# A change to a kernel

A Trainium2 kernel in Tile. Each change is traced through the code before it is run; then its result is given, and at the end why.

## The inputs

From the reference program:

~~~python
D_MODEL = 1024
BATCH = 1
SEQ = 1024
DEPTH = 1
M_HEADS = 4
M_HEAD_DIM = D_MODEL // M_HEADS
M_WIDTH = M_HEADS * M_HEAD_DIM
M_CONV = 4
M_CHUNK = 128
R_HEAD_DIM = 64
R_WIDTH = D_MODEL
R_HEADS = R_WIDTH // R_HEAD_DIM
R_DECAY_RANK = 64
R_AAA_RANK = 64
R_GATE_RANK = 128
R_GN_EPS = 64e-5
D_FF = 128 * ((8 * D_MODEL // 3 + 127) // 128)
LN_EPS = 1e-5
ALPHA = (2 * DEPTH) ** 0.25
BETA = (8 * DEPTH) ** -0.25
R_COLS = 3 * R_WIDTH + R_DECAY_RANK + R_AAA_RANK + R_GATE_RANK
W_IN_SPLITS = (M_WIDTH, M_WIDTH, M_WIDTH, M_WIDTH, M_HEADS, M_HEADS, R_COLS, D_MODEL, D_MODEL)
W_IN_COLS = 4 * M_WIDTH + 2 * M_HEADS + R_COLS + 2 * D_MODEL
R_SPLITS = (R_WIDTH, R_WIDTH, R_WIDTH, R_DECAY_RANK, R_AAA_RANK, R_GATE_RANK)
kernel_name = 'hybrid_mlstm_rwkv7_macaron_deepnorm'
_first_inputs = setup_inputs
_narrow_inputs = setup_inputs
~~~

The reference program's inputs, by name, type and shape:

~~~text
x: float32 [1, 1024, 1024]
ffn1_w_gate: float32 [1, 1024, 2816]
ffn1_w_up: float32 [1, 1024, 2816]
ffn1_w_down: float32 [1, 2816, 1024]
ln1_g: float32 [1, 1024]
ln1_b: float32 [1, 1024]
w_in: float32 [1, 1024, 9480]
m_conv_w: float32 [1, 4, 2048]
m_conv_b: float32 [1, 2048]
m_i_bias: float32 [1, 4]
m_f_bias: float32 [1, 4]
m_norm_g: float32 [1, 1024]
r_mu: float32 [1, 3328]
r_w0: float32 [1, 1024]
r_w2: float32 [1, 64, 1024]
r_a0: float32 [1, 1024]
r_a2: float32 [1, 64, 1024]
r_g2: float32 [1, 128, 1024]
r_k_k: float32 [1, 1024]
r_k_a: float32 [1, 1024]
r_r_k: float32 [1, 16, 64]
r_gn_g: float32 [1, 1024]
r_gn_b: float32 [1, 1024]
w_branch_a: float32 [1, 1024, 1024]
w_branch_b: float32 [1, 1024, 1024]
w_out: float32 [1, 1024, 1024]
ln2_g: float32 [1, 1024]
ln2_b: float32 [1, 1024]
ffn2_w_gate: float32 [1, 1024, 2816]
ffn2_w_up: float32 [1, 1024, 2816]
ffn2_w_down: float32 [1, 2816, 1024]
ln3_g: float32 [1, 1024]
ln3_b: float32 [1, 1024]
~~~

## The kernel

This version passes the check below. Parts that the changes do not touch are left out, as marked.

~~~python
import math
from contextlib import ExitStack, contextmanager
import concourse.bass as bass
import concourse.tile as tile
from concourse import mybir
from concourse.masks import make_identity
F32 = mybir.dt.float32
F32R = mybir.dt.float32r
I32 = mybir.dt.int32
AF = mybir.ActivationFunctionType
ALU = mybir.AluOpType
AX = mybir.AxisListType
PSUM = bass.MemoryType.PSUM
P = 128
T = 1024
D = 1024
NK = D // P
DFF = 2816
NF = DFF // P
ALPHA = 2.0 ** 0.25
LN_EPS = 1e-5
DECAY = math.exp(-0.5)
ALL = slice(None)
LOW = 100000
MAGIC = float(0x5F3759DF)
class Net:
    def __init__(self, ctx, tc, ins, out):
        self.ctx, self.tc, self.nc, self.I, self.out = ctx, tc, tc.nc, ins, out
        tp = lambda **kw: ctx.enter_context(tc.tile_pool(**kw))
        self.cp = tp(name="cp", bufs=1)
        self.gp = {}
        self.sp = self.rp = self.ep = self.wp = None
        self.pp = tp(name="pp", bufs=1, space=PSUM)
        self.dp = tp(name="dp", bufs=1, space=bass.MemoryType.DRAM)
        self.n = 0
    def nm(self, s):
# ... lines 37 to 43 stand in the diff
    def shared(self, name, tags):
        with self.pool(name) as p:
            self.gp.update((t, p) for t in tags)
# ... lines 47 to 53 stand in the diff
            yield
    def s(self, tag, shape, dt=F32, bufs=2):
        if tag in self.GLOBAL:
            return self.gp[tag].tile(shape, dt, tag=tag, bufs=self.GLOBAL[tag], name=self.nm(tag))
        return self.sp.tile(shape, dt, tag=tag, bufs=bufs, name=self.nm(tag))
    def unit(self, shape=(P, T), dt=F32, tag="u"):
        return self.s(tag, list(shape), dt, bufs=self.UB)
    def half(self, shape=(P, 512), tag="v"):
        return self.s(tag, list(shape), bufs={"v": self.VB, "h": 6, "pj": 4, "vv": 2, "bv": 3}[tag])
    def low(self):
        return self.tc.high_priority(offset=-LOW)
    def high(self, n):
        return self.tc.high_priority(offset=n)
    @contextmanager
    def phase(self, name, UB=1, VB=2, MT="v", side=None):
        self.UB, self.VB, self.MT = UB, VB, MT
        with self.pool(name, side) as self.sp:
            yield
    def ps(self, tag, shape=(P, 512)):
        return self.pp.tile(list(shape), F32, tag=tag, bufs={"a": 1, "g": 2, "b": 2, "c": 2, "d": 1}[tag],
                            name=self.nm("ps" + tag))
    def consts(self):
        nc = self.nc
        self.ident = self.cp.tile([P, P], F32, name="ident")
        make_identity(nc, self.ident)
    def consts2(self):
        nc = self.nc
# ... lines 81 to 85 left out
        self.same = self.cp.tile([P, P], F32R, name="same")
# ... lines 87 to 90 left out
        for e in range(2):
            for sl in range(2):
                strict = sl == 1 - e
                for half in range(2):
                    r = self.smask[64 * half:64 * half + 64, e, 64 * sl:64 * sl + 64]
                    nc.gpsimd.affine_select(r, r, pattern=[[1, 64]], compare_op=ALU.is_gt if strict else ALU.is_ge,
                                            fill=0.0, base=0, channel_multiplier=-1)
    def split(self, src, hi, lo, hi_eng="act", lo_eng="pool"):
        nc = self.nc
        if hi_eng == "act":
            nc.scalar.copy(hi, src)
        else:
            nc.vector.tensor_copy(hi, src)
        eng = nc.gpsimd if lo_eng == "pool" else nc.vector
        eng.tensor_tensor(lo, src, hi.bitcast(F32), op=ALU.subtract)
    def load_w(self, w, c0, k0=0, nk=NK, cols=P, lo_eng="pool", alt=""):
        hl = [self.s("w" + alt, [P, nk, cols], F32R) for _ in range(2)]
        n = 512 // cols
        for k in range(0, nk, n):
            raw = self.s("raw" + alt, [P, n, cols])
            r0 = (k0 + k) * P
            self.nc.sync.dma_start(raw, w[r0:r0 + n * P, c0:c0 + cols].rearrange("(k p) c -> p k c", p=P))
            self.split(raw, *self.cut(hl, ALL, slice(k, k + n)), lo_eng=lo_eng)
        return hl
    def mm3(self, out, a, b, first, last, more=False):
        for i, (u, v) in enumerate(((0, 0), (0, 1), (1, 0))):
            self.nc.tensor.matmul(out, a[u], b[v], start=first and i == 0, stop=last and i == 2, skip_group_check=more)
    @staticmethod
    def cut(pair, *idx):
        return tuple(t[idx] for t in pair)
    def rsqrt(self, v, y, shape, neg=False):
        nc = self.nc
        t = self.s("rst", list(shape), bufs=4)
        nc.vector.tensor_scalar(y.bitcast(I32), v.bitcast(I32), -0.5, MAGIC, op0=ALU.mult, op1=ALU.add)
        for _ in range(3):
# ... lines 126 to 128 left out
    def to_T(self, nat, tt, xT, banks="ad"):
        nc = self.nc
        for q in range(NK // 4):
            pt = self.ps(banks[q])
            for j in range(4):
                k = 4 * q + j
                nc.tensor.transpose(pt[:, j * P:(j + 1) * P], nat[:, k * P:(k + 1) * P], self.ident)
            hi, lo = (t[:, 4 * q:4 * q + 4, tt % 4 * P:(tt % 4 + 1) * P] for t in xT[tt // 4])
            p3 = pt.rearrange("p (k t) -> p k t", t=P)
            nc.scalar.copy(hi, p3)
            nc.vector.tensor_tensor(lo, p3, hi.bitcast(F32), op=ALU.subtract)
    def new_xT(self):
        return [self.s("xT", [P, NK, 512], F32R) for _ in range(2)]
    def x_at(self, xT, k, t0, n):
        h, o = t0 // 512, t0 % 512
        return tuple(t[:, k, o:o + n] for t in xT[h])
    def bcast_row(self, v, tag):
        t = self.s(tag, [P, D], bufs=1)
        self.nc.sync.dma_start(t, v[0:1, :].to_broadcast([P, D]))
        return t
    def big(self, pool):
        return pool.tile([P, NK, 512], F32R, tag=self.nm("xq"), bufs=1, name=self.nm("xq"))
    @staticmethod
    def halves(hl):
        return [tuple(t[:, 4 * c:4 * c + 4] for t in hl) for c in range(2)]
    def put(self, cmb, p, t, bank):
        nc = self.nc
        pt = self.ps(bank)
        for k in range(4):
            nc.tensor.transpose(pt[:, k * P:(k + 1) * P], t[:, k * P:(k + 1) * P], self.ident)
        hi, lo = (c[:, :, p * P:(p + 1) * P] for c in cmb)
# ... lines 160 to 178 stand in the diff
    def raws(self, pre, f, k0, names=("gate", "up")):
        out = []
        for n in names:
            raw = self.ring("rw")
            self.nc.sync.dma_start(raw.rearrange("p (k c) -> p k c", c=P),
                                   self.I[f"{pre}_w_{n}"][0][k0 * 512:(k0 + 1) * 512, f * P:(f + 1) * P]
                                   .rearrange("(k p) c -> p k c", p=P))
            out.append(raw)
        return out
    def cut_w(self, t):
        hl = self.ring("wr"), self.ring("wr")
        self.split(t, *hl)
        return [x.rearrange("p (k c) -> p k c", c=P) for x in hl]
    def weights(self, b11, b12, b21, b22):
        sub = lambda o, a, b: self.nc.vector.tensor_tensor(o, a, b, op=ALU.subtract)
        t1, t2, t3, t4 = (self.ring("tw") for _ in range(4))
        out = {}
        out[0] = self.cut_w(b11)
        sub(t1, b12, b11)
        sub(t2, b22, t1)
        out[2] = self.cut_w(t2)
        out[1] = self.cut_w(b21)
        sub(t3, b22, b12)
        out[3] = self.cut_w(t3)
        out[4] = self.cut_w(t1)
        sub(t4, b21, t2)
        out[5] = self.cut_w(t4)
        out[6] = self.cut_w(b22)
        return out
    def gate_up(self, cmb, f, ws, hD, c0=0, c1=512):
        nc = self.nc
        cs = slice(c0, c1)
        add = lambda o, a, b: nc.vector.tensor_tensor(o, a[:, cs], b, op=ALU.add)
        pr = lambda ps, i, first: self.prod(ps, ws[i], cmb[i], first, cs)
        p1, sg0, u2, u3, up1, sg1, up0 = (self.ring("e", c1 - c0) for _ in range(7))
        X, Y, Z = self.ps("g"), self.ps("b"), self.ps("c")
# ... lines 215 to 222 stand in the diff
        add(u2, Y, p1)
        pr(X, 1, False)
        nc.scalar.activation(sg0, X[:, cs], AF.Silu)
        pr(Y, 3, False)
        add(u3, Y, p1)
        pr(Z, 4, True)
        add(up1, Z, u3)
        pr(Y, 5, False)
        add(sg1, Y, p1)
        nc.scalar.activation(sg1, sg1, AF.Silu)
        nc.vector.scalar_tensor_tensor(up1, sg1, 0.5, up1, op0=ALU.mult, op1=ALU.mult)
        store(1, up1)
        pr(Z, 6, False)
        add(up0, Z, u2)
        nc.vector.scalar_tensor_tensor(up0, sg0, 0.5, up0, op0=ALU.mult, op1=ALU.mult)
# ... lines 238 to 304 stand in the diff
                    nc.vector.scalar_tensor_tensor(yd, yd, ALPHA, acc[j][c], op0=ALU.mult, op1=ALU.add)
                if t0 == 6:
# ... lines 307 to 331 stand in the diff
            self.mv = self.s("lnmv", [P, 2, 2], bufs=2)
        st = self.s("lnst", [P, 2, 6], bufs=2)
        for i in range(2):
            nc.vector.bn_stats(st[:, i], y[tt][:, i * 512:(i + 1) * 512])
        nc.vector.bn_aggr(self.mv[:, tt % 2], st)
        nb = self.s("lnn", [P, 1], bufs=2)
        nc.vector.tensor_scalar(nb, self.mv[:, tt % 2, 0:1], -1.0, None, op0=ALU.mult)
        nc.scalar.activation(y[tt], y[tt], AF.Identity, bias=nb)
        nc.vector.tensor_tensor(y[tt], y[tt], gb, op=ALU.mult)
        if tt % 2 == 0:
            return
        v = self.s("lnv", [P, 2], bufs=2)
        r = self.s("lnr", [P, 2], bufs=2)
        nc.vector.tensor_scalar(v, self.mv[:, :, 1], 1.0, LN_EPS, op0=ALU.mult, op1=ALU.add)
        self.rsqrt(v, r, (P, 2))
        for i in range(2):
            t = y[tt - 1 + i]
            nc.vector.scalar_tensor_tensor(t, t, r[:, i:i + 1], bb, op0=ALU.mult, op1=ALU.add)
            then(tt - 1 + i)
    def vectors(self):
        nc, I = self.nc, self.I
        spec = [("r_mu", 26), ("r_a0", 8), ("r_w0", 8), ("r_k_k", 8), ("r_k_a", 8), ("r_r_k", 8), ("r_gn_g", 8), ("r_gn_b", 8),
                ("m_conv_b", 16), ("m_norm_g", 8), ("m_conv_w", 64)]
        self.V = {}
        cols = []
        cur, used, start = None, 0, 0
        for name, n in spec:
            if cur is None or used + n > P:
                cur = [len(cols), 0, []]
                cols.append(cur)
                used = 0
            cur[2].append((name, n, used))
            used += n
            cur[1] = used
        for gi, used, items in cols:
            nat = self.s("vnat", [P, P], bufs=1)
            for name, n, o in items:
                src = I[name][0]
                if name == "m_conv_w":
                    src = src.rearrange("j (k p) -> (j k) p", p=P)
                elif name == "r_r_k":
                    src = src.rearrange("(k a) p -> k (a p)", a=2)
                else:
                    src = src.rearrange("(k p) -> k p", p=P)
                nc.sync.dma_start(nat[o:o + n, :], src)
# ... lines 377 to 389 left out
    def proj_many(self, xT, items, w=None, alts=None, halves=(0, 1), ps=None, lo_eng="pool"):
        w = self.I["w_in"][0] if w is None else w
        alts = alts or [""] * len(items)
        ws = [self.load_w(w, c0, lo_eng=lo_eng, alt=alt) for (c0, _), alt in zip(items, alts)]
        for hh in halves:
            for wt, alt, (_, evict) in zip(ws, alts, items):
                p = self.ps(ps or ("g" if alt else "a"))
                for k in range(NK):
                    self.mm3(p, self.cut(wt, ALL, k), self.x_at(xT, k, hh * 512, 512), k == 0, k == NK - 1)
                evict(hh, p)
    def shifted(self, c0, mi, tag="v"):
# ... lines 401 to 404 left out
        def evict(hh, p):
            s = self.half(tag=tag)
# ... lines 407 to 412 left out
            outs.append(s)
        return (c0, evict), outs
    R0 = 4104
    def rwkv_small(self, x1T):
# ... lines 417 to 427 left out
        self.gdD, self.wadD = self.dram("gdD", P), self.dram("wadD", 2 * P)
        i0, wa = self.shifted(self.R0 + 3072, 24)
        i1, gd = self.shifted(self.R0 + 3200, 25)
        self.proj_many(x1T, [i0, i1], alts=["", "f"])
        for hh in range(2):
            sl = slice(hh * 512, hh * 512 + 512)
            nc.scalar.activation(wa[hh][0:64], wa[hh][0:64], AF.Tanh)
            hi, lo = (self.s("v", [P, 512], F32R, bufs=self.VB) for _ in range(2))
            self.split(wa[hh], hi, lo, lo_eng="dve")
            for i, (t, r) in enumerate(((hi, 0), (lo, 0), (lo, 64), (hi, 64))):
                nc.sync.dma_start(self.wadD[64 * i:64 * i + 64, sl], t[r:r + 64].bitcast(F32))
            nc.scalar.activation(gd[hh], gd[hh], AF.Sigmoid)
            nc.sync.dma_start(self.gdD[:, sl], gd[hh])
    def rwkv_prep(self, x1T, p):
        nc, I, V = self.nc, self.I, self.V
        csl = slice(p * P, (p + 1) * P)
        raw = self.half([P, 4, P])
        for i, w in enumerate((I["r_w2"], I["r_a2"])):
            for j in range(2):
                nc.sync.dma_start(raw[64 * j:64 * j + 64, i], w[0][:, csl])
        wah = self.s("wah", [P, 2, P], F32R, bufs=1)
        wal = self.wal
        nc.vector.tensor_copy(wah, raw[:, 0:2])
        for i in range(2):
            r = slice(64 * i, 64 * i + 64)
            nc.vector.tensor_tensor(wal[r, i], raw[r, i], wah[r, i].bitcast(F32), op=ALU.subtract)
        o = dict(p=p, wah=wah, wal=wal)
        def proj(j):
            it, outs = self.shifted(self.R0 + 1024 * j + p * P, 8 * j + p, "vv" if j == 2 else "pj")
            self.proj_many(x1T, [it])
# ... lines 458 to 461 left out
    def rwkv_half(self, o, hh):
        nc, V, v = self.nc, self.V, self.half
# ... lines 464 to 472 left out
        sl = slice(hh * 512, hh * 512 + 512)
        AR = self.s("AR", [P, 4, 256], bufs=3)
# ... lines 475 to 493 left out
        wad = [self.s("v", [P, 512], F32R, bufs=self.VB) for _ in range(2)]
        for i in range(2):
            nc.gpsimd.dma_start(wad[i], self.wadD[i * P:(i + 1) * P, sl])
# ... lines 497 to 505 left out
        for c in (slice(j * P, j * P + P) for j in range(4)):
# ... lines 507 to 510 left out
        A = other(AR)
        nc.vector.tensor_tensor(A[:, :, :, 1:], c4(nkn)[:, :, :, 1:], c4(Pd)[:, :, :, :63], op=ALU.mult)
        nc.gpsimd.tensor_scalar(A[:, :, :, 0:1], c4(nkn)[:, :, :, 0:1], 1.0, None, op0=ALU.mult)
# ... lines 514 to 523 left out
        hi, lo = (self.s("v", [P, 512], F32R, bufs=self.VB) for _ in range(2))
        self.split(t1, hi, lo, lo_eng="dve")
        pq = self.ps("b")
        nc.tensor.matmul(pq, self.same, hi, start=True, stop=False)
        nc.tensor.matmul(pq, self.same, lo, start=False, stop=True)
        bv = self.half(tag="bv")
        nc.vector.tensor_tensor(bv, pq, o["V"][hh], op=ALU.mult)
        return dict(u=2 * p + hh, p=p, hh=hh, AR=AR, BK=BK, PC=PC, bv=bv, vv=o["V"][hh])
    def rwkv_scores(self, o):
        nc = self.nc
        AR, BK = o["AR"], o["BK"]
        SC = o["SC"] = self.s("SC", [P, 2, 4, 2, P], bufs=2)
        for i in range(2):
            pts = [self.ps("b"), self.ps("b")]
            for j in range(4):
                n2, e = 2 * i + j // 2, j % 2
                for h in range(2):
                    hs = slice(64 * h, 64 * h + 64)
                    nc.tensor.matmul(pts[h][:, j * P:(j + 1) * P], BK[hs, n2, e * P:(e + 1) * P],
                                     AR[hs, n2, e * P:(e + 1) * P], start=True, stop=True)
# ... lines 544 to 548 left out
        LD, XD = (self.dp.tile([32, 32, 32], F32, tag=t_, bufs=3, name=self.nm(t_)) for t_ in ("LD", "XD"))
        for q in range(4):
            e = 1 - q // 2
            src = SC[32 * q:32 * q + 32, e, :, :, 32 * q:32 * q + 32]
            nc.sync.dma_start(LD[8 * q:8 * q + 8].rearrange("m s t -> s m t"), src.rearrange("s n h t -> s (n h) t"))
# ... lines 554 to 557 left out
        for g in range(4):
            gs = slice(32 * g, 32 * g + 32)
# ... lines 560 to 563 left out
        for s in range(31):
            J, n = s // 4 + 1, 31 - s
            row = L0[:, s:s + 1, s + 1:] if s < 16 else L1[:, s - 16:s - 15, s - 15:]
            if J <= 2:
                for j in range(J):
                    xs = X[:, j, s + 1:]
                    nc.vector.scalar_tensor_tensor(xs, row[:, 0], X[:, j, s:s + 1], xs, op0=ALU.mult, op1=ALU.add)
                continue
            tv = tmp[:, :J * n].rearrange("p (c t) -> p c t", t=n)
            nc.vector.tensor_tensor(tv, row.to_broadcast([P, J, n]),
# ... lines 574 to 585 left out
    def rwkv_inverse(self, o):
        nc = self.nc
        SC, XD = o["SC"], o["XD"]
# ... lines 589 to 602 left out
        for e in range(2):
            hs = slice(64 * (1 - e), 64 * (1 - e) + 64)
            nc.vector.transpose(XN[hs], x4(e)[hs, :, 0:32])
        YB = XN
        pt = self.ps("b", (P, 8, 64))
        for e in range(2):
            q0 = 2 * (1 - e)
            r0, r1 = slice(32 * q0, 32 * q0 + 32), slice(32 * q0 + 32, 32 * q0 + 64)
# ... lines 611 to 615 left out
        for e in range(2):
            q0 = 2 * (1 - e)
            r0, r1 = slice(32 * q0, 32 * q0 + 32), slice(32 * q0 + 32, 32 * q0 + 64)
# ... lines 619 to 621 left out
    def rwkv_chain(self, o):
        nc = self.nc
        AR, SC, BN, UV, XT, PC = (o[k] for k in ("AR", "SC", "BN", "UV", "XT", "PC"))
        H = [slice(0, 64), slice(64, 128)]
# ... lines 626 to 654 left out
    def rwkv_out(self, o):
        nc = self.nc
        SC, UV, AR = (o[k] for k in ("SC", "UV", "AR"))
        Y = o["Y"] = AR[:, :, 0:P].rearrange("p n (h v) -> p n h v", v=64)
        H = [slice(0, 64), slice(64, 128)]
        py = self.ps("b", (P, 4, 2, 64))
# ... lines 661 to 667 left out
    def rwkv_post(self, o):
        nc, V = self.nc, self.V
        p, hh, Y = (o[k] for k in ("p", "hh", "Y"))
        g2 = self.s("g2", [P, P], bufs=1)
        nc.sync.dma_start(g2, self.I["r_g2"][0][:, p * P:(p + 1) * P])
        sl = slice(hh * 512, hh * 512 + 512)
# ... lines 674 to 697 left out
        gd = self.half()
        nc.sync.dma_start(gd, self.gdD[:, sl])
        nc.tensor.matmul(pg, g2, gd, start=True, stop=True)
        nc.vector.scalar_tensor_tensor(z, z, V["r_gn_b"][:, p:p + 1], pg, op0=ALU.add, op1=ALU.mult)
        nc.scalar.dma_start(self.yrD[p * P:(p + 1) * P, sl], z)
    def dram(self, name, rows, cols=T):
        return self.dp.tile([rows, cols], F32, tag=name, name=name)
    def conv_proj(self, x1T, i):
# ... lines 706 to 718 left out
        self.proj_many(x1T, [(i * P, evict)], alts=["f"])
    def raw_proj(self, x1T, c0, dst):
# ... lines 721 to 725 left out
        self.proj_many(x1T, [(c0, evict)], alts=["f"])
    def v_proj(self, x1T, h):
        nc = self.nc
        ws = [self.load_w(self.I["w_in"][0], 2048 + 256 * h, k0=4 * j, nk=4, cols=256, alt="f") for j in range(2)]
        for q in range(2):
            ps = [self.ps("g", (P, 2, 256)) for _ in range(2)]
            for j in range(2):
                for i in range(4):
                    for k in range(4):
                        self.mm3(ps[i // 2][:, i % 2], self.x_at(x1T, 4 * j + k, (4 * q + i) * P, P), self.cut(ws[j], ALL, k),
# ... lines 736 to 741 left out
    def fillers(self, x1T):
        self.qkD, self.vD, self.moD = self.dram("qkD", 2048), self.dram("vD", 1024), self.dram("moD", 1024)
        self.gD = self.dram("gD", 2048)
# ... lines 745 to 750 left out
        return [kinds[k].pop(0) for k in 8 * "cm" + 4 * "cv" + 4 * "c" + 16 * "g"]
# ... lines 752 to 754 left out
    def mlstm_gates(self, x1T):
        nc, I = self.nc, self.I
        tmp = self.half([P, 16, 8, 4])
        free = list(range(16))
        sm = lambda keep=None: self.cp.tile([P, 8, 4], F32, name=keep) if keep else tmp[:, free.pop()]
        raw = self.s("raw", [P, NK, 36])
        nc.gpsimd.memset(raw, 0.0)
        src = I["w_in"][0]
        for j in range(2):
            nc.sync.dma_start(raw[:, :, 32 * j:32 * j + 4],
                              src[:, 4096 + 4 * j:4100 + 4 * j].rearrange("(k p) c -> p k c", p=P))
        w = self.s("w", [P, NK, 100], F32R)
        self.split(raw, w[:, :, 0:36], w[:, :, 64:100])
        nc.scalar.copy(w[:, :, 36:64], raw[:, :, 4:32])
        bias = self.cp.tile([100, 1], F32, name="mbias")
        nc.gpsimd.memset(bias, 0.0)
        nc.sync.dma_start(bias[0:4], I["m_i_bias"].rearrange("o h -> h o"))
        nc.sync.dma_start(bias[32:36], I["m_f_bias"].rearrange("o h -> h o"))
        ii, lf = sm(), sm()
        cst = self.half([P, 4, P])
# ... lines 775 to 780 left out
        for hh in range(2):
            p = self.ps("a")
            for k in range(NK):
# ... lines 784 to 786 left out
                nc.tensor.matmul(p[0:100], w[:, k], xh, start=k == 0, stop=k == NK - 1)
                if k == 0:
                    nc.tensor.matmul(p[0:36], w[:, k, 0:36], xl, start=False, stop=False)
            g = self.half([100, 512])
# ... lines 791 to 798 left out
        e, w1, ln, t = (sm() for _ in range(4))
# ... lines 800 to 820 left out
        def rows(a, c):
            nb = self.half([P, 4, P])
            nc.vector.tensor_copy(nb, b1(a, c))
            pr = self.ps("b", (P, 4, P))
            for h in range(4):
                nc.tensor.transpose(pr[:, h], nb[:, h], self.ident)
            return pr
        self.rows = rows
        cmb = cm.rearrange("p (o s) -> p o s", o=1).to_broadcast([P, 4, P])
        for c in range(8):
            pr = rows(u, c)
            dm = self.half([P, 4, P])
            tt_(dm, pr, cmb, op=ALU.add)
# ... lines 834 to 855 left out
    def mlstm_init(self):
        self.C = [self.s(f"C{h}", [P, 2, 257], bufs=1) for h in range(4)]
        self.hmD = self.dram("hmD", 1024)
        self.cmT = self.s("cmT", [P, P], bufs=1)
        self.causal(self.cmT, -1, [[1, P]])
    def mlstm_chunk(self, c):
        nc, V = self.nc, self.V
        u, mu, sin, flo, wk, dC = (self.mg[k] for k in ("u", "mu", "sin", "flo", "wk", "dC"))
        tsl = slice(c * P, (c + 1) * P)
        sc1 = lambda t, h: t[:, c, h:h + 1]
        qT, kT, mo = (self.s(n, [P, NK, P], bufs=2) for n in ("qT", "kT", "mo"))
        for t_, src in ((qT, self.qkD[0:1024, tsl]), (kT, self.qkD[1024:2048, tsl]), (mo, self.moD[:, tsl])):
            nc.sync.dma_start(t_, src.rearrange("(k p) t -> p k t", p=P))
# ... lines 869 to 874 left out
        nc.gpsimd.tensor_tensor(mo, mo, V["m_norm_g"].rearrange("p (k o) -> p k o", o=1).to_broadcast([P, NK, P]),
                                op=ALU.mult)
        pr = self.rows(mu, c)
        E = self.half([P, 4, P])
# ... lines 879 to 897 left out
        for h in range(4):
# ... lines 899 to 909 left out
            if c < 7:
                for j in range(2):
                    pc = self.ps("ad"[j])[:, :257]
# ... lines 913 to 943 left out
    def load_T(self, src, xT, rows=None, cols=None):
        n = cols if rows is None else rows
        raw = self.s("rT", [P, T], bufs=3)
        if rows is not None:
            self.nc.sync.dma_start(raw, src[rows * P:(rows + 1) * P, :])
            for hh in range(2):
                self.split(raw[:, hh * 512:hh * 512 + 512], *(t[:, rows] for t in xT[hh]), lo_eng="dve")
        else:
            raw = raw.rearrange("p (k t) -> p k t", t=P)
            self.nc.sync.dma_start(raw, src[:, cols * P:(cols + 1) * P].rearrange("(k p) t -> p k t", p=P))
            c = slice(cols % 4 * P, (cols % 4 + 1) * P)
            self.split(raw, *(t[:, :, c] for t in xT[cols // 4]), lo_eng="dve")
    def gated(self, i, g0, evict):
        nc = self.nc
        def ev(hh, p):
            sl = slice(hh * 512, hh * 512 + 512)
            g = self.half(tag=self.MT)
            nc.sync.dma_start(g, self.gD[g0 + i * P:g0 + (i + 1) * P, sl])
            nc.scalar.activation(g, g, AF.Sigmoid)
            nc.vector.tensor_tensor(g, p, g, op=ALU.mult)
            evict(sl, g)
        return i * P, ev
    def branch_b(self, xT, js):
        its = [self.gated(i, 1024, lambda sl, g, i=i: self.nc.sync.dma_start(self.mbD[i * P:(i + 1) * P, sl], g)) for i in js]
        self.proj_many(xT, its, self.I["w_branch_b"][0], alts=["", "f"], ps="g", lo_eng="dve")
    def branch_a(self, i, evict):
        nc = self.nc
        def ev(sl, g):
            m = self.half(tag=self.MT)
            nc.sync.dma_start(m, self.mbD[i * P:(i + 1) * P, sl])
# ... lines 974 to 1021 stand in the diff
            gbb.extend((net.bcast_row(ins["ln1_g"], "lng"), net.bcast_row(ins["ln1_b"], "lnb")))
            net.consts2()
        def fin1(tt, y):
            if tt % 4 == 0:
                x1T.append(net.new_xT())
            net.layer_norm(tt, y, *gbb, lambda t: done1(t, y))
        def done1(tt, y):
            nc.sync.dma_start(x1D[row(tt), :], y[tt])
            net.to_T(y[tt], tt, x1T)
        ctx.enter_context(net.pool("pad", "right")).tile([P, 8], F32, tag="pad", bufs=1, name="pad")
        x, h1, h2 = ins["x"][0], net.dram("h1", DFF), net.dram("h2", DFF)
        gx, gw, xs = ExitStack(), ExitStack(), ExitStack()
        with net.rings("R1"):
            with net.pool("W1") as net.wp, net.pool("X1") as xp, net.pool("E1", "right") as net.ep:
# ... lines 1036 to 1086 stand in the diff
                    f()
        pr = net.rwkv_prep(x1T, 0)
        units = [net.rwkv_half(pr, 0)]
        net.mlstm_gates(x1T)
        units.append(net.rwkv_half(pr, 1))
        net.rwkv_scores(units[0])
        net.rwkv_inverse(units[0])
        net.rwkv_scores(units[1])
        for u in range(16):
            if u % 2 == 0 and u < 14:
                pr = net.rwkv_prep(x1T, u // 2 + 1)
            with net.high(3000):
                net.rwkv_chain(units[u])
                with tc.issue_after(units[u]["last"].ins):
                    net.rwkv_out(units[u])
            if u % 2 and u < 14:
                units.append(net.rwkv_half(pr, 1))
            if u < 15:
                with net.high(2000):
                    net.rwkv_inverse(units[u + 1])
            if u % 2 == 0 and u < 14:
                units.append(net.rwkv_half(pr, 0))
            if u < 14:
                with net.high(3000):
                    net.rwkv_scores(units[u + 2])
            net.rwkv_post(units[u])
    with net.phase("C", UB=1, VB=5, MT="h"):
        net.mlstm_init()
        yrT = [net.new_xT() for _ in range(2)]
        for k in range(NK):
# ... lines 1117 to 1137 stand in the diff
        'ln3_g', 'ln3_b']
_OUTS = [((1, T, D), 'float32')]
def kernel(**inputs):
    import numpy as _np
    import concourse.bacc as _bacc
    import concourse.tile as _tile
    from concourse import mybir as _mybir
    from concourse.bass_utils import run_bass_kernel_spmd as _run
    nc = _bacc.Bacc("TRN2", target_bir_lowering=False, num_devices=1)
    arrays, args = {}, {}
    for name in _INS:
        a = _np.ascontiguousarray(inputs[name])
        arrays[f"in_{name}_dram"] = a
        args[name] = nc.dram_tensor(f"in_{name}_dram", a.shape, _mybir.dt.from_np(a.dtype), kind="ExternalInput").ap()
    outs = []
    for i, (shape, dtype) in enumerate(_OUTS):
        dt = _mybir.dt.from_np(_np.dtype(dtype))
        outs.append(nc.dram_tensor(f"out_{i}_dram", shape, dt, kind="ExternalOutput").ap())
    with _tile.TileContext(nc) as tc:
        build(tc, args, outs[0])
    r = _run(nc, [arrays], core_ids=[0])
    return r.results[0]["out_0_dram"]
~~~

## The check

Each version is built for the chip and then run in the instruction-level simulator with its race detector on. The run must end, and the outputs must be finite and agree with the reference within bounds. A version can fail by a data race, a semaphore race, a deadlock, NaN or inf, wrong values, a read of memory that it has not written, or a refusal by the build. The simulator fills memory that was never written with NaN and refuses most reads of bytes that still belong to an earlier tile. Tile gives a tile its slot at its first write; tiles of one tag take their slots in the order in which the code first writes them, while other ready work may be reordered; a deadlock over slots is found when the kernel is built.

## Change 1, to the kernel above

~~~diff
--- before.py
+++ after.py
@@ -37,7 +37,7 @@
         self.n += 1
         return f"{s}_{self.n}"
     GLOBAL = {"xT": 4, "raw": 2, "w": 4, "rawf": 2, "wf": 4, "f": 2, "bnd3": 2}
-    RING = {"rw": (8, F32), "tw": (6, F32), "wr": (14, F32R), "e": (14, F32)}
+    RING = {"rw": (8, F32), "tw": (6, F32), "wr": (14, F32R), "e": (14, F32), "hr": (4, F32)}
     def pool(self, name, side=None):
         return self.tc.tile_pool(name=name, bufs=1, side=side, reuse_waits="tile")
     @contextmanager
@@ -47,7 +47,8 @@
             yield
     def ring(self, tag, n=512):
         bufs, dt = self.RING[tag]
-        return {"e": self.ep, "wr": self.wp}.get(tag, self.rp).tile([P, 512], dt, tag=tag, bufs=bufs, name=self.nm(tag))[:, :n]
+        w = 384 if tag == "hr" else 512
+        return {"e": self.ep, "wr": self.wp}.get(tag, self.rp).tile([P, w], dt, tag=tag, bufs=bufs, name=self.nm(tag))[:, :n]
     @contextmanager
     def rings(self, name):
         with self.pool(name, "right") as self.rp:
@@ -160,19 +161,20 @@
         p3 = pt.rearrange("p (k t) -> p k t", t=P)
         nc.scalar.copy(hi, p3)
         nc.vector.tensor_tensor(lo, p3, hi.bitcast(F32), op=ALU.subtract)
-    def put_sums(self, cmb, p, a1, a2, s1):
+    def put_sums(self, cmb, p, a1, a2, s1, banks="acd"):
         tt_ = self.nc.vector.tensor_tensor
-        self.put(cmb[0], p, a1[0], "a")
+        put = lambda i, t: self.put(cmb[i], p, t, banks[i % len(banks)])
+        put(0, a1[0])
         tt_(s1, a2[0], a2[1], op=ALU.add)
         tt_(a2[0], a1[0], a2[0], op=ALU.subtract)
-        self.put(cmb[1], p, a1[1], "c")
+        put(1, a1[1])
         tt_(a1[0], s1, a1[0], op=ALU.subtract)
-        self.put(cmb[2], p, a1[0], "d")
-        self.put(cmb[3], p, a2[0], "c")
+        put(2, a1[0])
+        put(3, a2[0])
         tt_(a1[1], a1[1], a1[0], op=ALU.subtract)
-        self.put(cmb[4], p, s1, "a")
-        self.put(cmb[5], p, a2[1], "c")
-        self.put(cmb[6], p, a1[1], "d")
+        put(4, s1)
+        put(5, a2[1])
+        put(6, a1[1])
     def prod(self, ps, w, x, first, cs):
         for k in range(4):
             self.mm3(ps[:, cs], self.cut(w, ALL, k), self.cut(x, ALL, k, cs), first and k == 0, k == 3, not first)
@@ -215,8 +217,7 @@
         hv = hD[f * P:(f + 1) * P, :].rearrange("r (p e t) -> r e p t", e=2, t=P)
         dma = (nc.scalar if f == NF - 1 else nc.sync).dma_start
         def store(e, t):
-            for p in range(c0 // P, c1 // P):
-                dma(hv[:, e, p], t[:, p * P - c0:(p + 1) * P - c0])
+            dma(hv[:, e, c0 // P:c1 // P], t.rearrange("r (p t) -> r p t", t=P))
         pr(X, 0, True)
         nc.scalar.copy(p1, X[:, cs])
         pr(Y, 2, True)
@@ -238,67 +239,72 @@
         store(0, up0)
     def gate_first(self, pre, src, cmb, hD):
         nc = self.nc
-        B = []
-        def pair(p):
-            a = [[self.ring("e") for _ in range(2)] for _ in range(2)]
+        B, A = [], []
+        pair = lambda p: self.put_sums(cmb, p, *A[p], self.ring("tw"))
+        for p in range(4):
+            if p == 3:
+                pair(0)
+            A.append([[self.ring("e") for _ in range(2)] for _ in range(2)])
             for e in range(2):
                 for c in range(2):
-                    nc.sync.dma_start(a[e][c], src[(2 * p + e) * P:(2 * p + e + 1) * P, c * 512:(c + 1) * 512])
+                    nc.sync.dma_start(A[p][e][c], src[(2 * p + e) * P:(2 * p + e + 1) * P, c * 512:(c + 1) * 512])
             if p < 2:
                 B.extend(self.raws(pre, 0, p))
-            self.put_sums(cmb, p, *a, self.ring("tw"))
-        pair(0)
         pair(1)
         ws = self.weights(*B)
         self.gate_up(cmb, 0, ws, hD, 0, 256)
         pair(2)
         pair(3)
         self.gate_up(cmb, 0, ws, hD, 256, 512)
-        self.gate_rest(pre, cmb, hD, 1)
+        return self.gate_rest(pre, cmb, hD, 1)
     def gate_rest(self, pre, cmb, hD, f0):
+        wd = self.I[f"{pre}_w_down"][0]
         for f in range(f0, NF):
             ws = self.weights(*(self.raws(pre, f, 0) + self.raws(pre, f, 1)))
+            if f == NF - 1:
+                ahead = [self.row_load(wd, hD, 0, 3, i) for i in range(2)]
             if f == 0:
                 self.gate_up(cmb, f, ws, hD, 0, 256)
                 self.gate_up(cmb, f, ws, hD, 256, 512)
             else:
                 self.gate_up(cmb, f, ws, hD)
-    def down_all(self, pre, src, hD, ln_cb, hook=None):
-        nc = self.nc
-        wd = self.I[f"{pre}_w_down"][0]
-        y, late = [], []
+        return ahead
+    def row_load(self, wd, hD, t0, n, f):
+        hr, raws = self.ring("hr", n * P), [self.ring("rw") for _ in range(2)]
+        self.nc.sync.dma_start(hr, hD[f * P:(f + 1) * P, t0 * P:(t0 + n) * P])
+        for c in range(2):
+            self.loaded = self.nc.sync.dma_start(raws[c], wd[f * P:(f + 1) * P, c * 512:(c + 1) * 512])
+        return hr, raws
+    def down_all(self, wd, nf, src, hD, ln_cb, hook=None, ahead=()):
+        nc = self.nc
+        y, late, ahead = [], [], list(ahead)
         if self.wp is self.sp:
             self.ring("wr")
-        for tag, shape, bufs in (("lng", [P, D], 1), ("hr", [P, 384], 4), ("lnb", [P, D], 1)):
-            self.s(tag, shape, bufs=bufs)
         for t0, n in ((0, 3), (3, 3), (6, 2)):
             acc = [[self.ps(tag) for _ in range(2)] for tag in "gbc"[:n]]
-            for f in range(NF):
-                hr = self.s("hr", [P, 384], bufs=4)[:, :n * P]
-                nc.sync.dma_start(hr, hD[f * P:(f + 1) * P, t0 * P:(t0 + n) * P])
+            for f in range(nf):
+                hr, raws = ahead.pop(0) if ahead else self.row_load(wd, hD, t0, n, f)
+                if (t0, f) == (6, 17):
+                    self.held = self.loaded
                 h = self.ring("wr", n * P), self.ring("wr", n * P)
                 self.split(hr, *h, lo_eng="dve")
                 ds = []
                 for c in range(2):
-                    raw = self.ring("rw")
-                    dma = nc.sync.dma_start(raw, wd[f * P:(f + 1) * P, c * 512:(c + 1) * 512])
-                    if (t0, f) == (6, 17):
-                        self.loaded = dma
                     d = self.ring("wr"), self.ring("wr")
-                    self.split(raw, *d, lo_eng="dve")
+                    self.split(raws[c], *d, lo_eng="dve")
                     ds.append(d)
-                if f == 4 and t0 == 0 and hook:
+                if f == min(4, nf // 4) and t0 == 0 and hook:
                     hook()
-                if f % 3 == 2 and late:
+                if (f % 3 == 2 if nf == NF else f % 2) and late:
                     late.pop(0)()
-                if f == 12:
+                if f == nf // 2:
                     for tt in range(t0, t0 + n):
                         t = self.unit()
                         nc.sync.dma_start(t, src[tt * P:(tt + 1) * P, :])
                         y.append(t)
                 for j in range(n):
                     for c in range(2):
-                        self.mm3(acc[j][c], self.cut(h, ALL, slice(j * P, (j + 1) * P)), ds[c], f == 0, f == NF - 1)
+                        self.mm3(acc[j][c], self.cut(h, ALL, slice(j * P, (j + 1) * P)), ds[c], f == 0, f == nf - 1)
             for j in range(n):
                 for c in range(2):
                     yd = y[t0 + j][:, c * 512:(c + 1) * 512]
@@ -307,25 +313,6 @@
                     ln_cb(t0 + j, y)
                 else:
                     late.append(lambda tt=t0 + j: ln_cb(tt, y))
-    def load_row(self, w, f, lo_eng="pool"):
-        raw = self.unit()
-        self.nc.sync.dma_start(raw, w[f * P:(f + 1) * P, :])
-        hl = self.unit(dt=F32R), self.unit(dt=F32R)
-        self.split(raw, *hl, lo_eng=lo_eng)
-        return hl
-    def down(self, hs, ds, y, first, tts, cb, t0=0):
-        nc = self.nc
-        for tt in tts:
-            for dhf in range(2):
-                dsl = slice(dhf * 512, dhf * 512 + 512)
-                po = self.ps("c")
-                for j in range(len(hs)):
-                    self.mm3(po, self.cut(hs[j], ALL, slice((tt - t0) * P, (tt - t0 + 1) * P)), self.cut(ds[j], ALL, dsl),
-                             j == 0, j == len(hs) - 1)
-                yd = y[tt][:, dsl]
-                nc.vector.scalar_tensor_tensor(yd, yd, ALPHA if first else 1.0, po, op0=ALU.mult, op1=ALU.add)
-            if cb:
-                cb(tt)
     def layer_norm(self, tt, y, gb, bb, then):
         nc = self.nc
         if tt % 2 == 0:
@@ -974,48 +961,17 @@
             nc.vector.tensor_tensor(g, g, m, op=ALU.add)
             evict(sl, g)
         return self.gated(i, 0, ev)
-    def mix_first(self, xT, i):
-        it = self.branch_a(i, lambda sl, g: self.nc.sync.dma_start(self.mgD[i * P:(i + 1) * P, :], g))
-        self.proj_many(xT, [it], self.I["w_branch_a"][0], alts=["f" if i % 2 else ""], halves=(0,), ps="g", lo_eng="dve")
-    def mix_out(self, hT, y, ln_cb, load_y):
-        nc = self.nc
-        def hl():
-            t = self.unit(dt=F32R)
-            return t[:, 0:512], t[:, 512:1024]
-        def merge(hh, js, ps):
-            hs = [hl() for _ in js]
-            self.proj_many(hT, [self.branch_a(j, lambda sl, g, h=h: self.split(g, *h, lo_eng="dve"))
-                                for j, h in zip(js, hs)], self.I["w_branch_a"][0], ["", "f"], halves=(hh,), ps=ps, lo_eng="dve")
-            return hs
-        def rows(g):
-            return [self.load_row(self.I["w_out"][0], j, "dve") for j in (2 * g, 2 * g + 1)]
-        def merged(g):
-            hs = [hl() for _ in range(2)]
-            for j, h in zip((2 * g, 2 * g + 1), hs):
-                m = self.half(tag=self.MT)
-                nc.sync.dma_start(m, self.mgD[j * P:(j + 1) * P, :])
-                self.split(m, *h, lo_eng="dve")
-            return hs
-        first = rows(0), merged(0)
-        load_y(0)
-        early = {(0, 3): merge(0, (6, 7), "g"), (1, 0): merge(1, (0, 1), "b")}
-        for hh in range(2):
-            for g in range(NK // 2):
-                if hh == g == 0:
-                    ds, hs = first
-                else:
-                    ds = rows(g)
-                    hs = early.get((hh, g)) or (merge(1, (2 * g, 2 * g + 1), "g") if hh else merged(g))
-                if (hh, g) == (0, 3):
-                    load_y(1)
-                self.down(hs, ds, y, g == 0, range(4 * hh, 4 * hh + 4), ln_cb if g == NK // 2 - 1 else None, 4 * hh)
+    def mix(self, xT, js, halves=(0,)):
+        its = [self.branch_a(j, lambda sl, g, j=j: self.nc.sync.dma_start(self.mgD[j * P:(j + 1) * P, sl], g)) for j in js]
+        alts = ["", "f"] if len(js) == 2 else ["f" if js[0] % 2 else ""]
+        self.proj_many(xT, its, self.I["w_branch_a"][0], alts, halves=halves, ps="g", lo_eng="dve")
 def build(tc, ins, out):
     with ExitStack() as ctx:
         net = Net(ctx, tc, ins, out)
         nc = tc.nc
         net.consts()
         x1D, x2D = (net.dp.tile([T, D], F32, tag=n, name=n) for n in ("x1D", "x2D"))
-        net.yrD, net.mbD, net.mgD = net.dram("yrD", 1024), net.dram("mbD", 1024), net.dram("mgD", 768, 512)
+        net.yrD, net.mbD, net.mgD = net.dram("yrD", 1024), net.dram("mbD", 1024), net.dram("mgD", 1024)
         row = lambda tt: slice(tt * P, (tt + 1) * P)
         x1T, gbb = [], []
         def hook1():
@@ -1036,51 +992,47 @@
                 d = net.big(xp)
                 s4 = d[:, 0:4], d[:, 4:8]
                 (a22, s1), (s3, a12), (s2, a11) = (net.halves([net.big(xp) for _ in range(2)]) for _ in range(3))
-                net.gate_first("ffn1", x, [a11, a12, s2, s3, s1, a22, s4], h1)
+                ahead = net.gate_first("ffn1", x, [a11, a12, s2, s3, s1, a22, s4], h1)
             gx.enter_context(net.shared("gx", ("xT",)))
             gw.enter_context(net.shared("gw", [t for t in net.GLOBAL if t != "xT"]))
             with net.phase("A", UB=6, side="right"):
                 net.wp = net.sp
-                net.down_all("ffn1", x, h1, fin1, hook1)
+                net.down_all(ins["ffn1_w_down"][0], NF, x, h1, fin1, hook1, ahead)
         middle(net, ins, x1T, x1D)
-        y, gb2 = [], []
-        def load_ln():
-            gb2.extend((net.bcast_row(ins["ln2_g"], "lng"), net.bcast_row(ins["ln2_b"], "lnb")))
-        def load_y(hh):
-            for tt in range(4 * hh, 4 * hh + 4):
-                nc.sync.dma_start(y[tt], x1D[row(tt), :])
-        def fin2(tt):
-            net.layer_norm(tt, y, *gb2, lambda t: nc.sync.dma_start(x2D[row(t), :], y[t]))
+        gw.close()
+        gb2, gb3 = [], []
         c2 = slice(0, 512), slice(512, 1024)
-        with net.phase("D", UB=10, VB=5, side="right"):
-            load_ln()
-            v = [net.half() for _ in range(5)]
-            yt = [net.s("y", [P, D], bufs=8) for _ in range(8)]
-            y.extend(yt[4:] + yt[:4])
-            net.mix_out(net.hmT, y, fin2, load_y)
-            a, b = net.new_xT(), net.new_xT()
-            gw.close()
+        def rows(v):
+            return net.bcast_row(ins[v + "_g"], "lng"), net.bcast_row(ins[v + "_b"], "lnb")
+        def fin2(tt, y):
+            net.layer_norm(tt, y, *gb2, lambda t: done2(t, y))
+        def done2(tt, y):
+            nc.sync.dma_start(x2D[row(tt), :], y[tt])
+            if tt % 2:
+                net.put_sums(cmb, tt // 2, *([t[:, c] for c in c2] for t in y[tt - 1:tt + 1]), net.ring("tw"), "ad")
+        with net.rings("R2"):
             xp = xs.enter_context(net.pool("X2"))
-            (a11, a12), (s2, s3), (s1, a22) = net.halves(a), net.halves(b), net.halves([net.big(xp) for _ in range(2)])
+            (a11, a12), (s2, s3) = (net.halves(net.new_xT()) for _ in range(2))
+            s1, a22 = net.halves([net.big(xp) for _ in range(2)])
             d = net.big(xp)
             cmb = [a11, a12, s2, s3, s1, a22, (d[:, 0:4], d[:, 4:8])]
-            for p in range(4):
-                net.put_sums(cmb, p, *([y[2 * p + e][:, c] for c in c2] for e in range(2)), net.half())
-        with net.rings("R2"):
-            net.wp = net.rp
-            with net.pool("E2", "right") as net.ep:
-                net.gate_rest("ffn2", cmb, h2, 0)
+            with net.phase("O", UB=5, side="right"):
+                net.wp = net.sp
+                net.down_all(ins["w_out"][0], NK, x1D, net.mgD, fin2, lambda: gb2.extend(rows("ln2")))
+            with net.pool("E2", "right") as net.ep, net.pool("W2", "right") as net.wp:
+                ahead = net.gate_rest("ffn2", cmb, h2, 0)
             xs.close()
             with net.phase("F", UB=6, side="right"):
-                gb3 = []
-                net.down_all("ffn2", x2D, h2,
+                gb3.extend(rows("ln3"))
+                net.wp = net.sp
+                net.down_all(ins["ffn2_w_down"][0], NF, x2D, h2,
                              lambda tt, y: net.layer_norm(tt, y, *gb3, lambda t: nc.sync.dma_start(out[0, row(t), :], y[t])),
-                             lambda: gb3.extend((net.bcast_row(ins["ln3_g"], "lng"), net.bcast_row(ins["ln3_b"], "lnb"))))
+                             None, ahead)
         gx.close()
 def middle(net, ins, x1T, x1D):
     nc, tc = net.nc, net.tc
     with net.phase("B", VB=4):
-        with tc.issue_after(net.loaded.ins):
+        with tc.issue_after(net.held.ins):
             net.rwkv_small(x1T)
             with net.low():
                 for f in net.fillers(x1T):
@@ -1117,21 +1069,25 @@
             net.load_T(net.yrD, yrT, rows=k)
         for c in range(4):
             net.mlstm_chunk(c)
-        hmT = net.hmT = [net.new_xT()]
+        hmT = [net.new_xT()]
         with net.low():
             for i in range(0, NK, 2):
                 net.branch_b(yrT, (i, i + 1))
             for c in range(4):
                 net.load_T(net.hmD, hmT, cols=c)
             for i in range(4):
-                net.mix_first(hmT, i)
+                net.mix(hmT, (i,))
         for c in range(4, 8):
             net.mlstm_chunk(c)
         for i in range(4, 6):
-            net.mix_first(hmT, i)
+            net.mix(hmT, (i,))
         hmT.append(net.new_xT())
         for c in range(4, 8):
             net.load_T(net.hmD, hmT, cols=c)
+    with net.phase("D", VB=6):
+        net.mix(hmT, (6, 7))
+        for j in range(0, NK, 2):
+            net.mix(hmT, (j, j + 1), (1,))
 _INS = ['x', 'ffn1_w_gate', 'ffn1_w_up', 'ffn1_w_down', 'ln1_g', 'ln1_b', 'w_in', 'm_conv_w', 'm_conv_b', 'm_i_bias',
         'm_f_bias', 'm_norm_g', 'r_mu', 'r_w0', 'r_w2', 'r_a0', 'r_a2', 'r_g2', 'r_k_k', 'r_k_a', 'r_r_k', 'r_gn_g',
         'r_gn_b', 'w_branch_a', 'w_branch_b', 'w_out', 'ln2_g', 'ln2_b', 'ffn2_w_gate', 'ffn2_w_up', 'ffn2_w_down',
~~~

### Trace

1. The hunks, in order.
- `RING` gains "hr" (4 slots); `ring` makes it [P, 384] in `self.rp`.
- `put_sums` takes a `banks` string, indexed `i % len(banks)`.
- `store` in `gate_up` becomes one DMA per `e`.
- `gate_first` loads ahead into ring "e"; `gate_rest` prefetches two `row_load`s and returns them; `down_all` takes `wd`, `nf`, `ahead`, and loses its three placeholder tiles.
- `load_row` and `down` are removed.
- `mix_first` and `mix_out` give way to `mix`, storing into `mgD`, now [1024, 1024].
- `build`: new phase "O" runs `down_all` on `w_out`; `done2` calls `put_sums` with banks "ad"; pools R2, X2, W2 are rearranged.
- `middle`: `net.held`; new phase "D" of `mix` calls.

2. `store`. For c0=0, c1=256 the destination `hv[:, e, 0:2]` is [128, 2, 128] and `t` [128, 256] rearranges to the same. For 256..512 it is `2:4`; for the full width `0:4`. Shapes and columns match the removed loop.

3. `put_sums` banks. "acd" gives a,c,d,a,c,d,a. "ad" gives a,d,a,d,a,d,a. Each `put` writes its bank by transposes and drains it through ScalarE and VectorE into `cmb`. In phase O the accumulators hold "g", "b", "c"; "a" and "d" are free of them, so a late `put` between accumulating matmuls needs no held bank.

4. Ring "e", 14 slots, in `gate_first`. A[0], A[1], A[2] take 12. `pair(0)` reads and finishes A[0]; A[3] takes tiles 13 to 16 and needs two of A[0]'s slots. Its release needs only `pair(0)`, so that closes. After `pair(1)`, A[2] and A[3] hold 8 slots until `pair(2)` and `pair(3)`, which are traced after `gate_up(..., 0, 256)`. That leaves 6 slots for 7 tiles. Does the seventh write find a slot? First writes run p1, u2, sg0, u3, up1, sg1, up0. p1's last read is `add(sg1, Y, p1)`; u3's is `add(up1, Z, u3)`. Both finish before `add(up0, Z, u2)`, and neither depends on up0. With six live at sg1 and p1 released after it, up0 gets a slot. `pair(2)` also does not depend on `gate_up` through data: it writes `cmb` columns 256..383 while `gate_up` reads 0..255. It does share tag "c" (2 slots) with Z and tag "tw": s1 of `pair(2)` follows t1..t4, which `weights` releases. No cycle forms.

5. Prefetch in `gate_rest`. At f=21, `row_load(wd, hD, 0, 3, i)` for i=0,1 reads `hD` rows 0..255, columns 0..383. `gate_up` wrote these at f=0 and f=1, earlier in the trace. Ring "rw" has 8 slots: 4 from `raws` at f=21 plus 4 ahead make 8. "hr" takes 2 of 4. Both live in `self.rp`, R1 or R2, and phases A and F are opened inside those `with` blocks, so the tiles outlive E1/W1 and E2/W2. In `down_all`, f=0,1 of t0=0 pop them in order i=0,1 with n=3; f=2 onward loads afresh.

6. `held`. At (6, 17) `row_load` has just set `self.loaded`, so `self.held` is set by ffn1 before `middle` reads it. With nf=8 the test never fires, and nothing reads it later.

7. `mgD` writers. `mix(hmT, (i,))` for i=0..5 with half 0 writes rows 0..767, `sl` 0..511. Phase D writes rows 768..1023 of half 0, then all eight row blocks of half 1. Every byte is written before phase O reads `hD[f*P.., t0*P..]`, f=0..7, columns 0..383, 384..767, 768..1023. In phase D `MT` is "v" with VB=6; each evict takes g and m. `proj_many` uses "w", "wf", "raw", "rawf" from `gw`, and `gw.close()` comes after `middle`.

8. Phase O schedule, nf=8. The hook fires at f=min(4,2)=2, t0=0, filling `gb2` before any `fin2`. `late` pops on odd f.
- t0=0: y0..y2 load at f=4; `late` = 0,1,2.
- t0=3: f=1 pops tt0; f=3 pops tt1, finishing y0 and y1 and running `done2(0)`, `done2(1)`; f=4 loads y3..y5; f=5 pops tt2; f=7 finds nothing. `late` = 3,4,5.
- t0=6: f=1 pops 3, f=3 pops 4, f=4 loads y6, y7, f=5 pops 5; 6 and 7 run directly.
All eight are normalised in order, and the even/odd pairing of `self.mv` holds.

9. Tag "u" with UB=5. At t0=3, f=4: y2 is live, y0 and y1 are released after their stores and `put_sums`, so y3, y4 take fresh slots and y5 takes y0's or y1's. That release needs banks a/d, one "tw" slot and the `cmb` slots, none held by the f loop. At t0=6, f=4: y4 and y5 are live, y2 and y3 were finished at f=1; y6 and y7 fit. The peak stays within 5.

10. `done2` in place. `put_sums` overwrites `a1[0]`, `a1[1]`, `a2[0]`, halves of y[tt-1] and y[tt]. Are the `x2D` stores safe? `then(tt - 1 + i)` traces the store of the even tile, then the odd tile's scaling, its store, and only then `put_sums`. Both stores precede the overwrites in the trace, and Tile tracks the write-after-read. Rows 2p, 2p+1 and halves c match the removed loop. `cmb` is bound before `down_all` calls `fin2`.

11. Tag "xT", 4 slots. The two `new_xT()` calls make four tiles first written in `put` during phase O. hmT's four tiles are last read in phase D, which does not depend on phase O. First writes come as cmb[0] (first pair, hi then lo), then cmb[2] (second pair), the creation order. All four slots are free by then.

12. Ring "wr" in phase O comes from `net.sp`; six tiles per f against 14 slots, released by the matmuls of that f. The operands are float32r, written by `split` as in phase A.

13. Space per partition in phase O. R2: rw 16 KiB, tw 12, hr 6 = 34. xT 4×16 = 64. X2 3×16 = 48. O: wr 28, u 20, lng and lnb 8, plus small statistics tiles = 56 and a little. The sum is 202 KiB plus small tiles and `cp`, against about 208 usable by the Trainium skill's "SBUF — State Buffer". `cp` holds `ident`, `same`, `smask` and vectors, partly in lines left out, so the total cannot be closed in bytes. In the E2/W2 stage: 34+64+48+28+28 = 202 KiB, the former layout plus the 6 KiB of "hr". In ffn1: R1 34, W1 28, X1 7×16 = 112, E1 28 = 202 KiB. All three land on the same figure, each leaving about 6 KiB for `cp`, "pad" and small tiles.

14. Pool order. Left side: gx, gw opened; gw closed; X2 opened, closed by `xs.close()`; gx closed last. Right side: R2 encloses O, E2/W2 and F. Nesting is last-in first-out on each side. The removed placeholders wrote nothing and carried no waits.

15. Weighing. No printed line shows an unwritten read, a slot cycle or a wrong index. The remaining risks rank as space near the limit (step 13), then a slot deadlock on "e" or "u". The riskiest new access is the in-place `put_sums` on y, closed by the `x2D` store standing before it in `done2`. The forecast is a pass.

Verdict before the run: it passes the check (chance of passing: 66 in 100).

### Result

The version passed the check. It also gave the right result on a Trainium2 chip.

## Why change 1 passed

A near version deadlocked:

~~~text
DeadlockException: Deadlock detected!
Tile u_4075_22229 (needed by I-22230, InstDMACopy from kernel.py::302) is waiting for a slot of tag 'u' of pool 'O' (bufs=5); all of that tag's slots are held by u_3976_21830, u_3977_21832, u_3978_21834, u_4073_22225, u_4074_22227.
Tile psc_4058_22145 (needed by I-22146, InstMatmult from kernel.py::159) is waiting for a slot of tag 'c' of pool 'pp' (bufs=2); all of that tag's slots are held by psc_4010_21972, psc_4011_21973.
[cut]
~~~

From that version to this one:

~~~diff
--- before.py
+++ after.py
@@ -162,17 +162,18 @@
         nc.scalar.copy(hi, p3)
         nc.vector.tensor_tensor(lo, p3, hi.bitcast(F32), op=ALU.subtract)
-    def put_sums(self, cmb, p, a1, a2, s1):
+    def put_sums(self, cmb, p, a1, a2, s1, banks="acd"):
         tt_ = self.nc.vector.tensor_tensor
-        self.put(cmb[0], p, a1[0], "a")
+        put = lambda i, t: self.put(cmb[i], p, t, banks[i % len(banks)])
+        put(0, a1[0])
         tt_(s1, a2[0], a2[1], op=ALU.add)
         tt_(a2[0], a1[0], a2[0], op=ALU.subtract)
-        self.put(cmb[1], p, a1[1], "c")
+        put(1, a1[1])
         tt_(a1[0], s1, a1[0], op=ALU.subtract)
-        self.put(cmb[2], p, a1[0], "d")
-        self.put(cmb[3], p, a2[0], "c")
+        put(2, a1[0])
+        put(3, a2[0])
         tt_(a1[1], a1[1], a1[0], op=ALU.subtract)
-        self.put(cmb[4], p, s1, "a")
-        self.put(cmb[5], p, a2[1], "c")
-        self.put(cmb[6], p, a1[1], "d")
+        put(4, s1)
+        put(5, a2[1])
+        put(6, a1[1])
     def prod(self, ps, w, x, first, cs):
         for k in range(4):
@@ -1009,5 +1010,5 @@
             nc.sync.dma_start(x2D[row(tt), :], y[tt])
             if tt % 2:
-                net.put_sums(cmb, tt // 2, *([t[:, c] for c in c2] for t in y[tt - 1:tt + 1]), net.ring("tw"))
+                net.put_sums(cmb, tt // 2, *([t[:, c] for c in c2] for t in y[tt - 1:tt + 1]), net.ring("tw"), "ad")
         with net.rings("R2"):
             xp = xs.enter_context(net.pool("X2"))
~~~

The fragile place is the `put_sums` call in `done2`, which now runs as a late callback inside the f loop of `down_all` in phase O. For t0=3, `acc = [[self.ps(tag) for _ in range(2)] for tag in "gbc"[:n]]` holds both "c" slots (`"c": 2`) until the accumulators are added into y.

The rule comes from the code and the message: a tile keeps its slot until its last access is done, so a callback inside the loop must not need a tag that the accumulators fill when the accumulators' evacuation needs a slot that stays held until the callback ends.

The near version used `self.put(cmb[1], p, a1[1], "c")`. Counting the names that `nm` hands out identifies the tiles in the message. There psc_4058, that `put` for p=0, waited on psc_4010 and psc_4011. Those accumulate for y[5], whose load (u_4075) waited for one of five "u" slots, held by y[0] to y[4]. y[0] and y[1] are freed only after `put_sums`, which closes the cycle. Tile found it while building, so no program existed.

The `"ad"` argument, used through `banks[i % len(banks)]`, keeps all seven `put`s on tags that `acc` never takes. The kernel before the change also used "c" in `put_sums`, but called it after `mix_out`, or before and between `gate_up` calls, never inside an accumulation that holds both slots.

The trace in hindsight. The forecast was right. Steps 3 and 9 decided it: "a" and "d" lie outside `acc`, so y0 and y1 are released and y5 gets a slot.

Step 4 is false in "six live at sg1": five are live (p1, u2, sg0, up1, sg1), since u3's last read, `add(up1, Z, u3)`, comes earlier.

Step 13's three sums of 202 KiB recount correctly but rested on left-out `cp` lines; the pass settles that the space fits, and also the slot doubts on "e" and "u". Step 9's "takes y0's" and step 14's "carried no waits" were guesses. Step 15 named the in-place overwrite as the riskiest new access; the near version broke on the bank choice.

To carry over. When work that needs PSUM is moved into a callback inside an accumulation loop, list the tags whose slots the open accumulators fill and check that the callback uses none of them. Then follow which SBUF tiles stay held until the callback ends and whether the accumulators' evacuation needs one of those slots.
